# A change to a kernel

A Trainium2 kernel in raw Bass. Each change is traced through the code before it is run; then its result is given, and at the end why.

## The inputs

From the reference program:

~~~python
D_MODEL = 1024
BATCH = 1
SEQ = 256
DEPTH = 1
D_CONV = D_MODEL
CONV_WIDTH = 31
N_HEADS = 8
HEAD_DIM = 64
V_DIM = 2 * HEAD_DIM
ROT_DIM = HEAD_DIM // 4
ROPE_THETA = 500000.0
Q_BLOCK = 128
QK_W = N_HEADS * 2 * HEAD_DIM
V_W = N_HEADS * V_DIM
N_EXPERTS = 32
TOP_K = 4
D_FF = D_MODEL
SWIGLU_ALPHA = 1.702
SWIGLU_LIMIT = 7.0
EPS = 1e-6
IN_COLS = 2 * D_CONV + 2 * QK_W + V_W + 2 * D_MODEL
kernel_name = 'hybrid_conformer_diffattn_moe_block'
_drawn_inputs = setup_inputs
def setup_inputs(seed: int = 0) -> dict:
    key = jax.random.key(seed)
    ks = jax.random.split(key, 32)
    f32 = jnp.float32
    L = DEPTH
    def nrm(k, shape, scale):
        return jax.random.normal(k, shape, f32) * scale
    return {
        'x': nrm(ks[0], (BATCH, SEQ, D_MODEL), 1.0),
        'c': nrm(ks[1], (BATCH, D_MODEL), 1.0),
        'positions': (jnp.arange(SEQ, dtype=jnp.int32)[None, :]
                      + jax.random.randint(ks[2], (BATCH, 1), 0, 1024, dtype=jnp.int32)),
        'w_ada': nrm(ks[3], (L, D_MODEL, 6 * D_MODEL), 0.5 * D_MODEL ** -0.5),
        'b_ada': nrm(ks[4], (L, 6 * D_MODEL), 0.02),
        'norm1_g': 1.0 + nrm(ks[5], (L, D_MODEL), 0.1),
        'w_in': nrm(ks[6], (L, D_MODEL, IN_COLS), D_MODEL ** -0.5),
        'conv_w': nrm(ks[7], (L, CONV_WIDTH, D_CONV), CONV_WIDTH ** -0.5),
        'conv_b': nrm(ks[8], (L, D_CONV), 0.02),
        'conv_ln_g': 1.0 + nrm(ks[9], (L, D_CONV), 0.1),
        'conv_ln_b': nrm(ks[10], (L, D_CONV), 0.02),
        'w_conv_out': nrm(ks[11], (L, D_CONV, D_MODEL), D_CONV ** -0.5),
        'b_conv_out': nrm(ks[12], (L, D_MODEL), 0.02),
        'q_norm_g': 1.0 + nrm(ks[13], (L, HEAD_DIM), 0.1),
        'k_norm_g': 1.0 + nrm(ks[14], (L, HEAD_DIM), 0.1),
        'lambda_q1': nrm(ks[15], (L, HEAD_DIM), 0.1),
        'lambda_k1': nrm(ks[16], (L, HEAD_DIM), 0.1),
        'lambda_q2': nrm(ks[17], (L, HEAD_DIM), 0.1),
        'lambda_k2': nrm(ks[18], (L, HEAD_DIM), 0.1),
        'subln_g': 1.0 + nrm(ks[19], (L, V_DIM), 0.1),
        'w_attn_out': nrm(ks[20], (L, V_W, D_MODEL), V_W ** -0.5),
        'b_gate': nrm(ks[21], (L, 2 * D_MODEL), 0.02),
        'w_o': nrm(ks[22], (L, D_MODEL, D_MODEL), D_MODEL ** -0.5),
        'norm2_g': 1.0 + nrm(ks[23], (L, D_MODEL), 0.1),
        'w_router': nrm(ks[24], (L, D_MODEL, N_EXPERTS), D_MODEL ** -0.5),
        'b_router': nrm(ks[25], (L, N_EXPERTS), 0.01),
        'w_up': nrm(ks[26], (L, N_EXPERTS, D_MODEL, 2 * D_FF), D_MODEL ** -0.5),
        'b_up': nrm(ks[27], (L, N_EXPERTS, 2 * D_FF), 0.02),
        'w_down': nrm(ks[28], (L, N_EXPERTS, D_FF, D_MODEL), D_FF ** -0.5),
        'b_down': nrm(ks[29], (L, N_EXPERTS, D_MODEL), 0.02),
    }
def setup_inputs(seed=0):
    import zlib
    import numpy as np
    out = dict(_drawn_inputs(seed))
    spreads = {}
    factors = {'conv_b': 6.231,
     'conv_ln_g': 3.539,
     'conv_ln_b': 8.0,
     'b_conv_out': 6.887,
     'q_norm_g': 4.637,
     'k_norm_g': 5.349,
     'lambda_q1': 6.327,
     'lambda_k1': 8.0,
     'lambda_q2': 6.476,
     'lambda_k2': 8.0,
     'subln_g': 2.964,
     'b_gate': 8.0,
     'b_router': 4.571,
     'b_up': 8.0,
     'b_down': 8.0}
    for name, (base, spread) in spreads.items():
        noise = np.random.default_rng([zlib.crc32(name.encode()), seed]).standard_normal(out[name].shape)
        drawn = base * np.exp(spread * noise) if base else spread * noise
        out[name] = __import__('jax').numpy.asarray(drawn.astype(out[name].dtype))
    for name, factor in factors.items():
        out[name] = (out[name] * factor).astype(out[name].dtype)
    return out
~~~

## The kernel

This version passes the check below. Parts that the changes do not touch are left out, as marked.

~~~python
import math
from contextlib import ExitStack
import concourse.bass as bass
from concourse import mybir
F32 = mybir.dt.float32
BF16 = mybir.dt.bfloat16
I32 = mybir.dt.int32
U32 = mybir.dt.uint32
ALU = mybir.AluOpType
ACT = mybir.ActivationFunctionType
AX = mybir.AxisListType.X
P = 128
T = 256
TT = T // P
D = 1024
KD = D // P
NB = 512
HEADS = 8
HD = 64
VD = 128
ROT = 16
HALF = ROT // 2
THETA = 500000.0
TAPS = 31
PAD = TAPS - 1
EXPERTS = 32
TOPK = 4
SLOTS = 32
UCOLS = 64
GROUPS = P // SLOTS
CHUNKS = 6
EPS = 1e-6
PARTS = 5
MEAN_AT, VAR_AT = 2, 4
ALPHA = 1.702
LIMIT = 7.0
LAM_INIT = 0.2
SUBLN = 1.0 - LAM_INIT
BLOCKF = KD * NB
RING = 6
NSLOT = 12
GATE_SLOT, VALUE_SLOT, HEAD_SLOT, CONV_SLOT, SMALL_SLOT, ROW_SLOT = 6, 7, 8, 9, 10, 11
SLOT_ORDER = (HEAD_SLOT, 0, VALUE_SLOT, 1, ROW_SLOT, 2, 3, CONV_SLOT, GATE_SLOT, 4, 5, SMALL_SLOT)
AHEAD = NSLOT // CHUNKS
DGE_SCRATCH = 256
MOD_AT = 5
MASKED = -1e30
ROUTED = 4096.0
TWO_PI = 6.283185307179586
TWO_PI_HI = 6.28125
TWO_PI_MID = 0.0019350051879882812
TWO_PI_LO = 3.0199159819567e-07
ROUND = 12582912.0
PI_F = 3.1415925
def build(nc, x, c, positions, w_ada, b_ada, norm1_g, w_in, conv_w, conv_b, conv_ln_g, conv_ln_b,
# ... lines 56 to 58 left out
    with ctx:
        def sb(name, shape, dt=F32):
            return ctx.enter_context(nc.sbuf_tensor(name, shape, dt))
        def sem(name):
            return ctx.enter_context(nc.semaphore(name))
        W = sb("weights", [P, NSLOT * BLOCKF])
        def slot(i, a=0, b=BLOCKF):
            return W[:, BLOCKF * i + a:BLOCKF * i + b]
# ... lines 67 to 71 left out
        unit_ends = sb("unit_ends", [1, EXPERTS], I32)
# ... lines 73 to 79 left out
        def small(shape, dt=F32):
            nonlocal carved
            size = math.prod(shape[1:])
            width = (size + 1) // 2 if dt == BF16 else size
            flat = W[0:shape[0], BLOCKF * SMALL_SLOT + carved:BLOCKF * SMALL_SLOT + carved + width]
            carved += width
            assert carved <= BLOCKF
            flat = flat if dt == F32 else flat.bitcast(dt)
            if len(shape) == 2:
                return flat
            names = "abc"[:len(shape) - 1]
            return flat.rearrange(f"p ({' '.join(names)}) -> p {' '.join(names)}", **dict(zip(names, shape[1:])))
# ... lines 92 to 111 left out
        x1T = buf_d
# ... lines 113 to 202 left out
        PS = [ctx.enter_context(nc.psum_tensor(f"bank{i}", [P, NB], F32)) for i in range(8)]
        UP, GX, DOWN, TR = PS[0], PS[1], PS[2], PS[3]
        Y = PS[4:8]
        blk_full = [sem(f"blk_full{i}") for i in range(RING)]
        w_full = [sem(f"w_full{i}") for i in range(NSLOT)]
        chunk_used = [sem(f"chunk{j}_used") for j in range(CHUNKS)]
# ... lines 209 to 214 left out
        place_ready, ends_ready, r0_ready, r0_sum = (sem(n) for n in ("place_ready", "ends_ready", "r0_ready", "r0_sum"))
# ... lines 216 to 220 left out
        bank_full = [sem(f"bank_full{i}") for i in range(4)]
        bank_free = [sem(f"bank_free{i}") for i in range(4)]
        glu_sig, qk_ready, rope_ready, rope_arg = (sem(n) for n in ("glu_sig", "qk_ready", "rope_ready", "rope_arg"))
        act_step, dve_step, x_ssq = sem("act_step"), sem("dve_step"), sem("x_ssq")
        sc_full, s_max, exp_done, pa_ready, o_ready = (
            sem(n) for n in ("sc_full", "s_max", "exp_done", "pa_ready", "o_ready"))
        on_ready, lam_arg = (
            sem(n) for n in ("on_ready", "lam_arg"))
        conv_done, csq_ready, ln_ready, sw_sig, sw_lin, swish_ready = (
            sem(n) for n in ("conv_done", "csq_ready", "ln_ready", "sw_sig", "sw_lin", "swish_ready"))
        gate_ready, mixed, h_sq, h_rms, ws_ready, b2_done, pos0_ready = (
            sem(n) for n in ("gate_ready", "mixed", "h_sq", "h_rms", "ws_ready", "b2_done", "pos0_ready"))
        lg_ready, tw_ready, routed_ready, comb_ready, m_ready, oh_ready, units_ready = (
            sem(n) for n in ("lg_ready", "tw_ready", "routed_ready", "comb_ready", "m_ready",
                             "oh_ready", "units_ready"))
        mod_ready, ebias_ready, conv_sum, tables_kept, mod_summed, last_rows, in_cols2 = (
            sem(n) for n in ("mod_ready", "ebias_ready", "conv_sum", "tables_kept", "mod_summed", "last_rows", "in_cols2"))
        pick_ready, pickw_ready, sel_ready, gathered, xs_ready, xt_done, xm_ready, cmb_ready = (
            sem(n) for n in ("pick_ready", "pickw_ready", "sel_ready", "gathered", "xs_ready", "xt_done", "xm_ready", "cmb_ready"))
        glu_ready, sg_ready, act_ready, t_done, actT_ready, oe_ready, combined = (
            sem(n) for n in ("glu_ready", "sg_ready", "act_ready", "t_done", "actT_ready", "oe_ready", "combined"))
        UP_DONE, DOWN_DONE = chunk_used[3], chunk_used[5]
        out_left, out_right, stored, u_step = sem("out_left"), sem("out_right"), sem("stored"), sem("u_step")
        def block_of(w, col):
            return w[0, :, col:col + NB].rearrange("(k p) n -> p k n", p=P)
        def ada_block(col, i):
            return w_ada[0, :, col:col + 4 * NB].rearrange("(p k) n -> p k n", k=KD)[:, 2 * i:2 * i + 2, :]
        FIRST_ADA, FIRST_CONV = (0, 2, 3, 5), (1, 4)
        blocks = [None] * RING
        CONV0 = RING - 2
        for i in (2, 3):
            blocks.append(w_in[0, :, 0:2 * D].rearrange("(k p) (h n) -> p k h n", p=P, h=2)[:, :, :, T * i:T * i + T])
        ADA0 = [len(blocks), 0]
        blocks += [ada_block(4 * NB, i) for i in range(4)]
        QK0 = len(blocks)
# ... lines 256 to 268 left out
        SHIFT = (RING - len(blocks)) % RING
        def place(n):
            return (n + SHIFT) % RING
        def blk(n, k=KD):
            return W[:, place(n) * BLOCKF:(place(n) + 1) * BLOCKF].rearrange("p (k n) -> p k n", k=k)
        def first_ada(i, m):
            n, col = FIRST_ADA[i], D * m + T * i
            return (n, blk(n)[:, :, T * m:T * m + T], w_ada[0, :, col:col + T].rearrange("(p k) n -> p k n", k=KD))
        def first_conv(i):
            return blk(FIRST_CONV[i // 2], 8)[:, 4 * (i % 2):4 * (i % 2) + 4, :].rearrange("p (k h) n -> p k h n", h=2)
        def parts_of(n):
            return 0 if n in FIRST_CONV else 2 if n < CONV0 + 4 else 1
        loads_before = [sum(parts_of(m) for m in range(n + 1) if place(m) == place(n)) for n in range(len(blocks))]
        used = {}
        def used_by(n, use):
            used[n] = (bank_full[use % 4], use // 4 + 1)
        def chunk_slot(e, j):
            return (CHUNKS * e + j) % NSLOT
        def chunk_landed(e, j):
            return 16 * ((CHUNKS * e + j) // NSLOT + 1)
        def wslot(e, j):
            return slot(SLOT_ORDER[chunk_slot(e, j)])
        def up_chunk(e, g):
            return wslot(e, g).rearrange("p (r n) -> p r n", r=2)
        def down_chunk(e, h):
            return wslot(e, 4 + h).rearrange("p (g r n) -> p g r n", g=2, r=2)
        def up_group(flat, g):
            return flat.rearrange("p (h c b q) -> p h b c q", h=2, b=2, q=4)[:, g // 2, g % 2, :, :]
# ... lines 297 to 316 left out
        CONV_USE = use_of["conv", 4] - 4
        QK_USE = use_of["qk", 0]
        V_USE = [use_of["v", i] for i in range(4)]
        QKT_USE = use_of["qkT", 0]
        ADA_USE = [use_of["ada", 0], use_of["ada", 1]]
        YC_USE = [use_of["y_conv", i] for i in range(4)]
        OT_USE = use_of["oT", 0]
        YA_USE = use_of["y_attn", 0]
        WO_USE = use_of["w_o", 0]
        M2T_USE = [use_of["mod2T", i] for i in range(2)]
        X1T_USE = [use_of["x1T", i] for i in range(4)]
        LGT_USE, LG_USE, RK_USE, GA_USE, END_USE, CT_USE = (
# ... lines 329 to 331 left out
        MEAN_USE, VAR_USE = use_of["mean", 0], use_of["var", 0]
        def gate_use(h):
            return use_of["gate", h]
        def aT_use(h):
            return use_of["aT", h]
        def o_use(h):
            return use_of["o", h]
# ... lines 339 to 356 left out
        def bank(use):
            return PS[use % 4]
        def conv_bank(k):
            return PS[4 + k] if k < 4 else bank(CONV_USE + k)
        def full(eng, use):
            eng.wait_ge(bank_full[use % 4], use // 4 + 1)
        def freed(eng, use):
            eng.wait_ge(bank_free[use % 4], use // 4 + 1)
        def fill(pe, use):
            if use >= 4:
                pe.wait_ge(bank_free[use % 4], use // 4)
        def out_quarter(q):
            return out[0, :, T * q:T * q + T].rearrange("(t p) n -> p t n", p=P)
        block = ctx.enter_context(nc.Block())
        @block.sync
        def _(sp):
            sp.dma_start(cT[:], c.rearrange("b (p k) -> p (b k)", k=KD)).then_inc(in_c, 16)
            sp.dma_start(x_tok[:], x[0].rearrange("(t p) d -> p t d", p=P)).then_inc(in_x, 16)
            for i in range(4):
                for m in range(2):
                    n, dst, src = first_ada(i, m)
                    sp.dma_start(dst, src).then_inc(blk_full[place(n)], 16)
                if i == 0:
                    sp.wait_ge(zeroed, 1)
# ... lines 381 to 384 left out
                for h in range(2):
                    src = w_in[0, T * i:T * i + T, D * h:D * h + NB].rearrange("(k p) n -> p k n", p=P)
                    sp.dma_start(first_conv(i)[:, :, h, :], src).then_inc(conv_in[i], 16)
            def load_chunk(e, j):
                if j < 4:
                    src = w_up[0, e, 2 * P * j:2 * P * j + 2 * P, :].rearrange("(p r) n -> p (r n)", r=2)
                    dst = wslot(e, j)
                else:
                    src = w_down[0, e, NB * (j - 4):NB * (j - 4) + NB, :].rearrange("(p r) n -> p (r n)", r=4)
                    dst = wslot(e, j)
                if (e, j) == (EXPERTS - 1, CHUNKS - 1):
                    sp.dma_start(dst[:, 0:2 * D], src[:, 0:2 * D]).then_inc(w_full[chunk_slot(e, j)], 16)
                    sp.dma_start(dst[:, 2 * D:4 * D], src[:, 2 * D:4 * D]).then_inc(last_rows, 16)
                else:
                    sp.dma_start(dst, src).then_inc(w_full[chunk_slot(e, j)], 16)
            def load_bias(piece):
                src = b_up[0, :, D * piece:D * piece + D] if piece < 2 else b_down[0]
                for q in range(3):
                    sp.dma_start(ebias_in[piece][32 * q:32 * q + 32, :], src).then_inc(in_eb[piece], 16)
            for n, src in enumerate(blocks):
                if n < RING:
# ... lines 406 to 414 left out
                for half in range(parts_of(n)):
                    pair = parts_of(n) == 2
                    sp.dma_start(dst[:, :, T * half:T * half + T] if pair else dst,
                                 src[:, :, half, :] if pair else src).then_inc(blk_full[place(n)], 16)
            sp.wait_ge(*used[COUT0])
            load_chunk(0, 1)
# ... lines 421 to 424 left out
            sp.wait_ge(mod_ready, 16 * 12)
            full(sp, M2T_USE[1])
            sp.wait_ge(ebias_ready, 3 * PARTS)
            load_chunk(0, 4)
# ... lines 429 to 431 left out
            load_chunk(1, 0)
            full(sp, YA_USE + 3)
            load_chunk(1, 1)
            sp.wait_ge(mixed, 4)
            load_chunk(1, 2)
            for i in range(2):
                sp.wait_ge(*used[WO0 + i])
                load_chunk(1, 3 + i)
            full(sp, RK_USE)
            sp.wait_ge(comb_ready, 1)
            load_chunk(1, 5)
            sp.wait_ge(ends_ready, 1)
            for e in range(EXPERTS - AHEAD):
                end = sp.value_load(unit_ends[0:1, e:e + 1], min_val=e + 1, max_val=UCOLS - 1)
                for j in range(CHUNKS):
                    sp.wait_ge(chunk_used[j], end)
                    load_chunk(e + AHEAD, j)
            for q in (0, 1):
                sp.wait_ge(out_left, q + 1)
                sp.dma_start(out_quarter(q), x_tok[:, :, T * q:T * q + T]).then_inc(stored, 16)
            sp.wait_ge(stored, 16 * 2 * TT)
        @block.gpsimd
        def _(pool):
            g = nc.gpsimd
            n = 0
            def step(ins):
                nonlocal n
                n += 1
                ins.then_inc(made, 1)
                pool.wait_ge(made, n)
# ... lines 462 to 494 left out
            def part(ins, sem_, n):
                ins.then_inc(sem_, 1)
                pool.wait_ge(sem_, n)
            def parts(dst, src, sem_, n):
                part(g.tensor_copy(dst[0:96, :], src[0:96, :]), sem_, n + 1)
                part(g.tensor_tensor(src[0:96, :], src[0:96, :], dst[0:96, :], ALU.subtract), sem_, n + 2)
                for q in (1, 2):
                    rows = slice(32 * q, 32 * q + 32)
                    part(g.tensor_copy(dst[rows, :], src[rows, :]), sem_, n + 2 + q)
                part(g.tensor_tensor(dst[64:96, :], src[64:96, :], dst[64:96, :], ALU.subtract), sem_, n + PARTS)
# ... lines 505 to 523 left out
        MADE = 1 + 1 + 1 + 1 + 2 + 1 + 2 * TT + 2 + 3 + 2 + (1 + 2) + 1 + 1 + HALF + 1
        @block.scalar
        def _(act_e):
            s = nc.scalar
            def load(dst, src, into):
                act_e.dma_start(dst, src).then_inc(into, 16)
            act_e.wait_ge(in_c, 16)
            s.activation(c_sig[:], cT[:], ACT.Sigmoid).then_inc(act_step, 1)
# ... lines 532 to 562 left out
            def glu_gate(k):
                if k < 4:
                    act_e.wait_ge(lo_full, k + 1)
                else:
                    full(act_e, CONV_USE + k)
                    act_e.wait_ge(lo_free, k - 3)
                s.activation(sg_conv[:, k % 4, :], conv_bank(k)[:, T:2 * T], ACT.Sigmoid).then_inc(glu_sig, 1)
# ... lines 570 to 594 left out
            for i in range(4):
                full(act_e, V_USE[i])
                s.copy(v_tok[:, i % 2, NB * (i // 2):NB * (i // 2) + NB], bank(V_USE[i])[:, :]).then_inc(
                    bank_free[V_USE[i] % 4], 1)
            for i in range(8):
# ... lines 600 to 604 left out
            def keep_aT(h):
                use = aT_use(h)
                full(act_e, use)
                s.copy(aT[:], bank(use)[:, 0:384]).then_inc(bank_free[use % 4], 1)
            def attended(h):
                freed(act_e, o_use(h))
                for tt in range(TT):
                    if h:
                        act_e.wait_ge(o_ready, 2 * h + tt - 1)
                    s.activation(qk_junk[:, P * tt:P * tt + P], o_tok[:, tt, VD * h:VD * h + VD], ACT.Square,
                                 accum_out=ssq[:, tt * 8 + h:tt * 8 + h + 1]).then_inc(o_ready, 1)
# ... lines 616 to 644 left out
            def open_gates(i):
                s.activation(gates[:, KD * i:KD * i + KD, :], gates[:, KD * i:KD * i + KD, :], ACT.Sigmoid).then_inc(gate_ready, 1)
# ... lines 647 to 666 left out
            def square(tt, half):
                freed(act_e, WO_USE + 2 * tt + half)
                if tt or half:
                    act_e.wait_ge(h_sq, 2 * tt + half)
                s.activation(junk, x_tok[:, tt, NB * half:NB * half + NB], ACT.Square,
                             accum_out=h_ss[:, half, tt:tt + 1]).then_inc(h_sq, 1)
            def keep_x1T(i):
                tt, half = i // 2, i % 2
                full(act_e, X1T_USE[i])
                s.copy(x1T[:, 4 * half:4 * half + 4, P * tt:P * tt + P],
                       bank(X1T_USE[i])[:, :].rearrange("p (k t) -> p k t", k=4)).then_inc(bank_free[X1T_USE[i] % 4], 1)
            s.activation(c_sig[:, 0:1], eps[:], ACT.Sqrt)
            for i in range(3):
                square(i // 2, i % 2)
            for i in range(3):
                keep_x1T(i)
            square(1, 1)
            act_e.wait_ge(h_rms, 1)
            act_e.wait_ge(h_sq, 4)
            for tt in range(TT):
                s.activation(rstd2[:, tt:tt + 1], h_ss[:, 1, tt:tt + 1], ACT.Sqrt, scale=1.0 / D,
                             bias=h_bias[:, tt:tt + 1]).then_inc(h_rms, 1)
            full(act_e, LGT_USE)
            s.copy(lgT_sb, bank(LGT_USE)[:, 0:T]).then_inc(bank_free[LGT_USE % 4], 1)
            act_e.wait_ge(lg_ready, 1)
            for tt in range(TT):
                s.activation(tw[:, TOPK * tt:TOPK * tt + TOPK], top[:, tt, 0:TOPK], ACT.Exp, bias=top_neg[:, tt:tt + 1],
                             accum_out=tsum[:, tt:tt + 1]).then_inc(tw_ready, 1)
                s.activation(ex[:, tt, :], lg[:, tt, :], ACT.Exp, bias=top_neg[:, tt:tt + 1]).then_inc(tw_ready, 1)
            act_e.wait_ge(gathered, 1)
            s.copy(xg, GX[:, 0:T]).then_inc(xs_ready, 1)
            full(act_e, CT_USE)
            s.copy(combT, bank(CT_USE)[0:EXPERTS, 0:T]).then_inc(bank_free[CT_USE % 4], 1)
            act_e.wait_ge(ends_ready, 1)
            count = act_e.value_load(unit_ends[0:1, EXPERTS - 1:EXPERTS], min_val=EXPERTS, max_val=UCOLS - 1)
            with act_e.Fori(0, count) as u:
                act_e.wait_ge(glu_ready, u + 1)
                s.activation(sg, glu, ACT.Sigmoid, scale=ALPHA).then_inc(sg_ready, 1)
                act_e.wait_ge(gathered, u + 2)
                s.copy(xg, GX[:, 0:T]).then_inc(xs_ready, 1)
                act_e.wait_ge(t_done, u + 1)
                s.copy(actT, TR[:, 0:T].rearrange("p (r s) -> p r s", r=2)).then_inc(actT_ready, 1)
                s.copy(Cmb, TR[:, T:2 * T]).then_inc(cmb_ready, 1)
            for q in (2, 3):
                act_e.wait_ge(combined, q + 1)
                s.copy(x_tok[:, :, T * q:T * q + T], Y[q].rearrange("p (t n) -> p t n", t=TT)).then_inc(out_right, 1)
                act_e.wait_ge(out_right, q - 1)
                act_e.dma_start(out_quarter(q), x_tok[:, :, T * q:T * q + T]).then_inc(stored, 16)
        @block.vector
        def _(dve):
            v = nc.vector
            n = 0
            def step(ins):
                nonlocal n
                n += 1
                ins.then_inc(dve_step, 1)
                dve.wait_ge(dve_step, n)
# ... lines 724 to 757 left out
            def ada_row(gi):
                use = ADA_USE[gi]
                dve.wait_ge(in_rows2, 128)
                full(dve, use)
                bias = modrow2[:, 1, :] if gi else ada_bias[:, 1, :]
                v.tensor_tensor(modrow2[:, gi, :], bank(use)[:, :], bias, ALU.add).then_inc(bank_free[use % 4], 1)
            def mod_product(k):
                w, seen = (blk(ADA0[1] + j // 2, 2)[:, j % 2, :] for j in (k, max(k - 1, 0)))
                if k % 2 == 0:
                    dve.wait_ge(blk_full[place(ADA0[1] + k // 2)], 16 * loads_before[ADA0[1] + k // 2])
                if k:
                    dve.wait_ge(mod_summed, k)
                    ins = v.scalar_tensor_tensor(w, w, c_act[:, k, 0:1], seen, ALU.mult, ALU.add)
                else:
                    ins = v.tensor_scalar(w, w, c_act[:, 0, 0:1], None, ALU.mult)
                ins.then_inc(mod_summed, 1)
            def glu_tile(k):
                dve.wait_ge(glu_sig, k + 1)
                v.tensor_tensor(u_conv[:, k, PAD:PAD + T], conv_bank(k)[:, 0:T], sg_conv[:, k % 4, :],
                                ALU.mult).then_inc(lo_free if k < 4 else bank_free[(CONV_USE + k) % 4], 1)
            def tap(k, w):
                at = KD * w + k
                return convw[:, at:at + 1]
            def conv(pair, w0, w1):
# ... lines 782 to 789 left out
                for w in range(w0, w1):
                    for k in tiles:
# ... lines 792 to 794 left out
                        else:
                            dve.wait_ge(dve_step, n if w == w0 or (w == TAPS - 1 and k == tiles[1]) else n - 1)
                            ins = v.scalar_tensor_tensor(acc, u_conv[:, k, w:w + T], tap(k, w), acc,
                                                         ALU.mult, ALU.add)
# ... lines 799 to 880 left out
            def columns(gi, first):
                return bank(M2T_USE[gi])[:, :].rearrange("p (h r q z) -> p q h r z", h=2, r=2, q=4)[:, first:first + 2, :, :, 0]
# ... lines 883 to 887 left out
            def keep_o(h):
                use = o_use(h)
                if h == 0:
                    full(dve, QKT_USE + 7)
                full(dve, use)
                v.tensor_copy(o_tok[:, :, VD * h:VD * h + VD],
                              bank(use)[:, 0:2 * VD].rearrange("p (t e) -> p t e", t=2)).then_inc(bank_free[use % 4], 1)
# ... lines 895 to 942 left out
            def mix_conv(i):
                full(dve, YC_USE[i])
                for j in range(2):
                    k = 2 * i + j
                    ins = v.scalar_tensor_tensor(gates[:, k, :], bank(YC_USE[i])[:, T * j:T * j + T], cols[:, 56 + k:57 + k],
                                                 gates[:, k, :], ALU.add, ALU.mult)
                ins.then_inc(bank_free[YC_USE[i] % 4], 1)
# ... lines 950 to 975 left out
            for i in range(4):
                use = YA_USE + i
                full(dve, use)
                m = gates[:, 2 * i:2 * i + 2, :]
                ga = gates[:, KD + 2 * i:KD + 2 * i + 2, :]
# ... lines 981 to 984 left out
            def add_branch(tt, half):
                use = WO_USE + 2 * tt + half
                cs = slice(NB * half, NB * half + NB)
                full(dve, use)
                step(v.tensor_tensor(bank(use)[:, :], bank(use)[:, :], gate1[:, cs], ALU.mult))
                v.tensor_tensor(x_tok[:, tt, cs], x_tok[:, tt, cs], bank(use)[:, :], ALU.add).then_inc(bank_free[use % 4], 1)
            for i in range(3):
                add_branch(i // 2, i % 2)
            dve.wait_ge(h_sq, 3)
            v.tensor_scalar(h_bias[:], h_ss[:, 0, :], 1.0 / D, EPS, ALU.mult, ALU.add).then_inc(h_rms, 1)
            step(v.tensor_copy(area_k[:, 2128:2128 + KD], mod2[:, 1, :]))
            step(v.tensor_copy(area_k[:, 2128 + KD:2128 + 2 * KD], mod2[:, 0, :]))
            add_branch(1, 1)
            full(dve, X1T_USE[3])
            v.tensor_copy(x1T[:, 4:8, P:2 * P], bank(X1T_USE[3])[:, :].rearrange("p (k t) -> p k t", k=4)).then_inc(
                bank_free[X1T_USE[3] % 4], 1)
            dve.wait_ge(h_rms, 1 + TT)
            step(v.reciprocal(rstd2, rstd2))
            dve.wait_ge(place_ready, 1)
            v.tensor_copy(sel, esum[0:3 * EXPERTS, 0:1].to_broadcast([3 * EXPERTS, SLOTS])).then_inc(sel_ready, 1)
            dve.wait_ge(b2_done, 1)
            step(v.tensor_copy(b2[:], bank(RK_USE)[:, T + EXPERTS:T + 2 * EXPERTS]))
            full(dve, LG_USE)
            for tt in range(TT):
                ins = v.scalar_tensor_tensor(lg[:, tt, :], bank(LG_USE)[:, EXPERTS * tt:EXPERTS * tt + EXPERTS], rstd2[:, tt:tt + 1],
                                             b2[:], ALU.mult, ALU.add)
            ins.then_inc(bank_free[LG_USE % 4], 1)
# ... lines 1012 to 1046 left out
            full(dve, END_USE)
            v.tensor_copy(unit_ends[:], bank(END_USE)[0:1, 32:32 + EXPERTS]).then_inc(ends_ready, 1)
            v.tensor_copy(ecol[:, 3:5], bank(END_USE)[0:3 * EXPERTS, 0:2]).then_inc(bank_free[END_USE % 4], 1)
            freed(dve, END_USE)
            dve.wait_ge(ends_ready, 1)
            step(v.tensor_scalar(u_end, late_iota, ecol[:, 3:4], None, ALU.is_ge))
            step(v.scalar_tensor_tensor(onehot, late_iota, ecol[:, 4:5], u_end, ALU.is_ge, ALU.subtract))
            v.tensor_copy(onehot_b, onehot).then_inc(oh_ready, 1)
            v.scalar_tensor_tensor(ubase, late_iota[e, :], ecol[e, 4:5], onehot[e, :], ALU.subtract, ALU.mult).then_inc(oh_ready, 1)
            def apply_mod(link, at, done):
                seen = GX[:, T:2 * T].rearrange("p (r g s) -> p r g s", r=2, g=GROUPS)
                to = xgT.rearrange("p r (g s) -> p r g s", g=GROUPS)
                link(v.tensor_tensor(to, seen, xg_scale.unsqueeze(3).to_broadcast([P, 2, GROUPS, SLOTS]), ALU.mult), at)
                v.tensor_tensor(to, to, xg_shift.unsqueeze(3).to_broadcast([P, 2, GROUPS, SLOTS]), ALU.add).then_inc(done, 1)
# ... lines 1061 to 1063 left out
            b = units_bank
            v.tensor_copy(upos, b[:, 0:TT * UCOLS].rearrange("p (t u) -> p t u", t=TT)).then_inc(units_ready, 1)
            v.tensor_copy(uwt, b[:, 128:128 + TT * UCOLS].rearrange("p (t u) -> p t u", t=TT)).then_inc(units_ready, 1)
            dve.wait_ge(units_ready, 2)
            def make_pick(u):
                for tt in range(TT):
                    ins = v.tensor_scalar(pick[:, tt, :], place_s[:, 0, :], upos[:, tt, bass.ds(u, 1)], rstd2[:, tt:tt + 1],
                                          ALU.is_equal, ALU.mult)
                ins.then_inc(pick_ready, 1)
            def make_sel(u):
                v.tensor_copy(sel, onehot[:, bass.ds(u, 1)].to_broadcast([3 * EXPERTS, SLOTS])).then_inc(sel_ready, 1)
            count = dve.value_load(unit_ends[0:1, EXPERTS - 1:EXPERTS], min_val=EXPERTS, max_val=UCOLS - 1)
            PER_UNIT = 3
            with dve.Fori(0, count) as u:
                def link(ins, k):
                    ins.then_inc(u_step, 1)
                    dve.wait_ge(u_step, u * PER_UNIT + k)
# ... lines 1081 to 1105 left out
        def _(pe):
            t = nc.tensor
            def wait_block(n):
                pe.wait_ge(blk_full[place(n)], 16 * loads_before[n])
            def ada_rows(use, n0, i):
                wait_block(n0 + i)
                for k in (2 * i, 2 * i + 1):
                    for gi in range(4):
                        ins = t.matmul(bank(use)[32 * gi:32 * gi + 32, :], c_act[:, k, :], blk(n0 + i, 2)[:, k % 2, NB * gi:NB * gi + NB],
                                       start=(k == 0), stop=(k == KD - 1))
                ins.then_inc(*((ada_done, 1) if i < 3 else (bank_full[use % 4], 1)))
            def mod_row(i):
                if i:
                    pe.wait_ge(mod1_ready, i)
                wait_block(FIRST_ADA[i])
                for k in range(KD):
                    for gi in range(4):
                        ins = t.matmul(PS[0][32 * gi:32 * gi + 32, 0:P], c_act[:, k, :], blk(FIRST_ADA[i])[:, k, P * gi:P * gi + P],
                                       start=(k == 0), stop=(k == KD - 1))
                ins.then_inc(row_done, 1)
            def mod_col(i):
                pe.wait_ge(row_kept, i + 1)
                t.transpose(PS[0][:, P:2 * P], modrow[:, P * i:P * i + P], ident[:]).then_inc(col_done, 1)
            def turn_x(i):
                for odd in range(2):
                    for j in range(2):
                        k = 4 * i + 2 * j + odd
                        for tt in range(TT):
                            ins = t.transpose(PS[2 + odd][:, T * j + P * tt:T * j + P * tt + P], h1[:, tt, P * k:P * k + P], ident[:])
                    ins.then_inc(xT_done, 1)
            def conv_rows(i, tiles, halves=(0, 1)):
                for k in tiles:
                    for half in halves:
                        for kk in range(2):
                            ins = t.matmul(PS[4 + k][:, T * half:T * half + T], first_conv(i)[:, kk, half, P * k:P * k + P],
                                           h1T[:, 2 * i + kk, :], start=False, stop=True,
                                           skip_group_check=True)
                    if i == 3:
                        ins.then_inc(lo_full, 1)
                    elif k == 3 and halves[-1] == 1:
                        ins.then_inc(quarter_done, 1)
# ... lines 1147 to 1196 left out
            def proj(use, lhsT, tt, n):
                fill(pe, use)
                for k in range(KD):
                    ins = t.matmul(bank(use)[:, :], lhsT[:, k, P * tt:P * tt + P], blk(n)[:, k, :],
                                   start=(k == 0), stop=(k == KD - 1))
                ins.then_inc(bank_full[use % 4], 1)
            def channels(use, n, c, j, rhs):
                at = P * (2 * c + j)
                for k in range(KD):
                    ins = t.matmul(bank(use)[:, T * j:T * j + T], blk(n)[:, k, at:at + P], rhs[:, k, :],
                                   start=(k == 0), stop=(k == KD - 1))
                if j == 1:
                    ins.then_inc(bank_full[use % 4], 1)
# ... lines 1210 to 1216 left out
            def value(i):
                if i % 2 == 0:
                    wait_block(V0 + i // 2)
                proj(V_USE[i], h1T, i % 2, V0 + i // 2)
            for i in range(4):
                value(i)
            def turn_rows(gi):
                use = M2T_USE[gi]
                fill(pe, use)
                freed(pe, ADA_USE[gi])
                for h in range(2):
                    for r in range(2):
                        ins = t.transpose(bank(use)[:, P * (2 * h + r):P * (2 * h + r) + P],
                                          modrow2[:, gi, T * h:T * h + T].rearrange("p (c r) -> p r c", r=2)[:, r, :], ident[:])
                ins.then_inc(bank_full[use % 4], 1)
            def sum_rows():
                use = ADA_USE[1]
                fill(pe, use)
                pe.wait_ge(mod_summed, KD)
                total = blk(ADA0[1] + 3, 2)[:, 1, :]
                for gi in range(4):
                    ins = t.matmul(bank(use)[32 * gi:32 * gi + 32, :], ones[:, 0:32], total[:, NB * gi:NB * gi + NB],
                                   start=True, stop=True)
                ins.then_inc(bank_full[use % 4], 1)
            turn_rows(0)
            for i in range(8):
# ... lines 1243 to 1245 left out
                col = 2 * (i % 4)
                pe.wait_ge(qk_ready, 16 if i >= 4 else 8)
                for hh in range(2):
                    for tt in range(TT):
# ... lines 1250 to 1252 left out
            def turn(h):
                use = aT_use(h)
                fill(pe, use)
                pe.wait_ge(pa_ready, h + 1)
                for k in range(3):
                    ins = t.transpose(bank(use)[:, P * k:P * k + P], pa[:, P * k:P * k + P], ident[:])
                ins.then_inc(bank_full[use % 4], 1)
            def attend(h):
                use = aT_use(h)
                fill(pe, o_use(h))
                pe.wait_ge(bank_free[use % 4], use // 4 + 1)
                vh = v_tok[:, :, VD * h:VD * h + VD]
                use = o_use(h)
                o = bank(use)
                t.matmul(o[:, 0:VD], aT[:, 0:P], vh[:, 0, :], start=True, stop=True)
                t.matmul(o[:, VD:2 * VD], aT[:, P:2 * P], vh[:, 0, :], start=True, stop=False)
                t.matmul(o[:, VD:2 * VD], aT[:, 2 * P:3 * P], vh[:, 1, :], start=False, stop=True).then_inc(
                    bank_full[use % 4], 1)
# ... lines 1271 to 1308 left out
            def conv_out(i):
                if i % 2 == 0:
                    wait_block(COUT0 + i // 2)
                fill(pe, YC_USE[i])
                for j in range(2):
                    channels(YC_USE[i], COUT0 + i // 2, i % 2, j, conv_acc)
# ... lines 1315 to 1352 left out
            def turn_x1(i):
                use, tt, half = X1T_USE[i], i // 2, i % 2
                fill(pe, use)
                for j in range(4):
                    kk, r = 2 * half + j // 2, j % 2
                    ins = t.transpose(bank(use)[:, P * j:P * j + P],
                                      x_tok[:, tt, T * kk:T * kk + T].rearrange("p (c r) -> p r c", r=2)[:, r, :], ident[:])
                ins.then_inc(bank_full[use % 4], 1)
            def seed(q):
                t.matmul(Y[q].rearrange("p (t n) -> p t n", t=TT), ident[:], x_tok[:, :, T * q:T * q + T], start=True, stop=True,
                         skip_group_check=True)
            for i in range(4):
                turn_x1(i)
            seed(0)
            fill(pe, LGT_USE)
            for i in range(4):
                freed(pe, X1T_USE[i])
            pe.wait_ge(ws_ready, 2)
            for r in range(2):
                for g in range(GROUPS):
                    ins = t.matmul(bank(LGT_USE)[EXPERTS * g:EXPERTS * g + EXPERTS, 0:T], wr[:, 2 * g + r, :], x1T[:, 2 * g + r, :],
                                   start=(r == 0), stop=(r == 1))
            ins.then_inc(bank_full[LGT_USE % 4], 1)
            fill(pe, RK_USE)
            t.matmul(bank(RK_USE)[:, T + EXPERTS:T + 2 * EXPERTS], ones[:], wr_sum[:], start=True, stop=True).then_inc(b2_done, 1)
            fill(pe, LG_USE)
            freed(pe, LGT_USE)
            for tt in range(TT):
                ins = t.matmul(bank(LG_USE)[:, EXPERTS * tt:EXPERTS * tt + EXPERTS], lgT_sb[:, P * tt:P * tt + P], esum[:],
                               start=True, stop=True)
            ins.then_inc(bank_full[LG_USE % 4], 1)
            seed(1)
            freed(pe, LG_USE)
            pe.wait_ge(r0_ready, 1)
            for j in range(TT):
                for tt in range(j + 1):
                    ins = t.matmul(bank(LG_USE)[:, P + j:P + j + 1], upper[:, tt, P * j:P * j + P], routed0[:, tt:tt + 1],
                                   start=(tt == 0), stop=(tt == j))
            ins.then_inc(r0_sum, 1)
            seed(2)
            seed(3)
            pe.wait_ge(routed_ready, 1)
            b = bank(RK_USE)
            for tt in range(TT):
                t.matmul(b[0:EXPERTS, T:T + 1], routed[:, tt, :], ones_b[:, 0:1], start=(tt == 0), stop=(tt == TT - 1))
            for tt in range(TT):
                ins = t.matmul(b[0:EXPERTS, 0:T], routed[:, tt, :], upper[:, tt, :], start=(tt == 0), stop=(tt == TT - 1))
            ins.then_inc(bank_full[RK_USE % 4], 1)
            def gather():
                for tt in range(TT):
                    for g in range(GROUPS):
                        ins = t.matmul(GX[SLOTS * g:SLOTS * g + SLOTS, 0:T], pick[:, tt, :], x_tok[:, tt, T * g:T * g + T],
                                       start=(tt == 0), stop=(tt == TT - 1))
                ins.then_inc(gathered, 1)
            def transpose_halves(bank_, at, src):
                for r in range(2):
                    ins = t.transpose(bank_[:, at + P * r:at + P * r + P], src.rearrange("p (c r) -> p r c", r=2)[:, r, :], ident[:])
                return ins
            def combine(done=None):
                for tt in range(TT):
                    for q in range(GROUPS):
                        rows = slice(SLOTS * q, SLOTS * q + SLOTS)
                        ins = t.matmul(Y[q][:, T * tt:T * tt + T], Cmb[rows, P * tt:P * tt + P], oe[rows, :], start=False,
                                       stop=True, skip_group_check=True)
                        if done is not None and tt == TT - 1:
                            ins.then_inc(done, 1)
            def bias_rows(bank_, width, rows):
                for g in range(GROUPS):
                    t.matmul(bank_[SLOTS * g:SLOTS * g + SLOTS, 0:width], sel, rows(g), start=True, stop=False)
            def up_bias(g):
                return up_group(ebias[:, 0:2 * D], g)
            def down_bias(g):
                return ebias[:, 2 * D + T * g:2 * D + T * g + T]
# ... lines 1426 to 1432 left out
            for i in range(2):
                t.matmul(bank(END_USE)[0:3 * EXPERTS, i:i + 1], late_tri[:, i, :, :].rearrange("p a b -> p (a b)"), m_col[:, 0:1],
                         start=True, stop=True)
            t.matmul(bank(END_USE)[0:1, 32:32 + EXPERTS], m_col[:, 0:1], late_tri[:, 0, 0, :],
                     start=True, stop=True).then_inc(bank_full[END_USE % 4], 1)
            pe.wait_ge(xs_ready, 1)
            transpose_halves(GX, T, xg).then_inc(xt_done, 1)
            pe.wait_ge(comb_ready, 1)
            fill(pe, CT_USE)
            for tt in range(TT):
                ins = t.transpose(bank(CT_USE)[0:EXPERTS, P * tt:P * tt + P], comb[:, tt, :], ident[:])
            ins.then_inc(bank_full[CT_USE % 4], 1)
            pe.wait_ge(oh_ready, 2)
            freed(pe, END_USE)
            b = units_bank
            t.matmul(b[:, 0:TT * UCOLS].rearrange("p (t u) -> p t u", t=TT), late_down,
                     ubase.unsqueeze(1).to_broadcast([EXPERTS, TT, UCOLS]), start=True, stop=False)
            for tt in range(TT):
                t.matmul(b[:, UCOLS * tt:UCOLS * tt + UCOLS], rankT[:, P * tt:P * tt + P], onehot_b[e, :], start=False,
                         stop=(tt == TT - 1))
            freed(pe, CT_USE)
            for tt in range(TT):
                ins = t.matmul(b[:, P + UCOLS * tt:P + UCOLS * tt + UCOLS], combT[:, P * tt:P * tt + P], onehot[e, :],
                               start=True, stop=True)
            ins.then_inc(units_full, 1)
            pe.wait_ge(ebias_ready, 3 * PARTS)
            pe.wait_ge(ends_ready, 1)
            def unit(e, u):
                pe.wait_ge(xm_ready, u + 1)
                pe.wait_ge(sel_ready, u + 1)
                bias_rows(UP, NB, up_bias)
                for j in range(4):
                    w = up_chunk(e, j)
                    pe.wait_ge(w_full[chunk_slot(e, j)], chunk_landed(e, j))
                    for r in range(2):
                        for g in range(GROUPS):
                            ins = t.matmul(UP[SLOTS * g:SLOTS * g + SLOTS, :], xgT[:, r, SLOTS * j:SLOTS * j + SLOTS],
                                           up_group(w[:, r, :], g), start=False, stop=(j == 3 and r == 1))
                    ins.then_inc(chunk_used[j], 1)
                pe.wait_ge(oe_ready, u + 1)
                pe.wait_ge(cmb_ready, u + 1)
                combine()
                pe.wait_ge(units_ready, 2)
                bias_rows(DOWN, T, down_bias)
                pe.wait_ge(pick_ready, u + 2)
                gather()
                pe.wait_ge(pickw_ready, u + 1)
                for tt in range(TT):
                    t.transpose(TR[:, T + P * tt:T + P * tt + P], pickw[:, tt, :], ident[:])
                pe.wait_ge(act_ready, u + 1)
                transpose_halves(TR, 0, act).then_inc(t_done, 1)
                pe.wait_ge(xs_ready, u + 2)
                transpose_halves(GX, T, xg).then_inc(xt_done, 1)
                pe.wait_ge(actT_ready, u + 1)
                for h in range(2):
                    w = down_chunk(e, h)
                    pe.wait_ge(w_full[chunk_slot(e, 4 + h)], chunk_landed(e, 4 + h))
                    for g in range(2):
                        if (e, h, g) == (EXPERTS - 1, 1, 1):
                            pe.wait_ge(last_rows, 16)
                        at = SLOTS * (2 * h + g)
                        for r in range(2):
                            for q in range(GROUPS):
                                rows = slice(SLOTS * q, SLOTS * q + SLOTS)
                                ins = t.matmul(DOWN[rows, 0:T], actT[:, r, at:at + SLOTS], w[:, g, r, T * q:T * q + T],
                                               start=False, stop=(h == 1 and g == 1 and r == 1))
                    ins.then_inc(chunk_used[4 + h], 1)
            begin = 0
            for e in range(EXPERTS):
                end = pe.value_load(unit_ends[0:1, e:e + 1], min_val=e + 1, max_val=UCOLS - 1)
                with pe.Fori(begin, end) as u:
                    unit(e, u)
                begin = end
            pe.wait_ge(xm_ready, begin + 1)
            pe.wait_ge(cmb_ready, begin + 1)
            pe.wait_ge(oe_ready, begin + 1)
            combine(combined)
_INS = ['x', 'c', 'positions', 'w_ada', 'b_ada', 'norm1_g', 'w_in', 'conv_w', 'conv_b', 'conv_ln_g', 'conv_ln_b',
        'w_conv_out', 'b_conv_out', 'q_norm_g', 'k_norm_g', 'lambda_q1', 'lambda_k1', 'lambda_q2', 'lambda_k2',
        'subln_g', 'w_attn_out', 'b_gate', 'w_o', 'norm2_g', 'w_router', 'b_router', 'w_up', 'b_up', 'w_down', 'b_down']
def kernel(**inputs):
    import numpy as _np
# ... lines 1515 to 1518 left out
    for name in _INS:
        a = _np.ascontiguousarray(inputs[name])
        arrays[f"in_{name}"] = a
        args.append(nc.dram_tensor(f"in_{name}", a.shape, mybir.dt.from_np(a.dtype), kind="ExternalInput").ap())
    args.append(nc.dram_tensor("out_0", (1, T, D), F32, kind="ExternalOutput").ap())
# ... lines 1524 to 1527 left out
~~~

## The check

Each version is built for the chip and then run in the instruction-level simulator with its race detector on. The run must end, and the outputs must be finite and agree with the reference within bounds. A version can fail by a data race, a semaphore race, a deadlock, NaN or inf, wrong values, a read of memory that it has not written, or a refusal by the build. The simulator fills memory that was never written with NaN and refuses most reads of bytes that still belong to an earlier tile.

## Change 1, to the kernel above

~~~diff
--- before.py
+++ after.py
@@ -240,6 +240,7 @@
         glu_ready, sg_ready, act_ready, t_done, actT_ready, oe_ready, combined = (
             sem(n) for n in ("glu_ready", "sg_ready", "act_ready", "t_done", "actT_ready", "oe_ready", "combined"))
         UP_DONE, DOWN_DONE = chunk_used[3], chunk_used[5]
+        half_used, half_in, x1_half = sem("half_used"), sem("half_in"), sem("x1_half")
         out_left, out_right, stored, u_step = sem("out_left"), sem("out_right"), sem("stored"), sem("u_step")
         def block_of(w, col):
             return w[0, :, col:col + NB].rearrange("(k p) n -> p k n", p=P)
@@ -444,6 +445,13 @@
             for e in range(EXPERTS - AHEAD):
                 end = sp.value_load(unit_ends[0:1, e:e + 1], min_val=e + 1, max_val=UCOLS - 1)
                 for j in range(CHUNKS):
+                    if (e, j) == (0, 0):
+                        sp.wait_ge(half_used, end)
+                        src = w_up[0, AHEAD, 0:2 * P, :].rearrange("(p r) n -> p r n", r=2)
+                        sp.dma_start(up_chunk(AHEAD, 0)[:, 0, :], src[:, 0, :]).then_inc(half_in, 16)
+                        sp.wait_ge(chunk_used[0], end)
+                        sp.dma_start(up_chunk(AHEAD, 0)[:, 1, :], src[:, 1, :]).then_inc(w_full[chunk_slot(AHEAD, 0)], 16)
+                        continue
                     sp.wait_ge(chunk_used[j], end)
                     load_chunk(e + AHEAD, j)
             for q in (0, 1):
@@ -680,6 +688,8 @@
                 square(i // 2, i % 2)
             for i in range(3):
                 keep_x1T(i)
+            full(act_e, X1T_USE[3])
+            s.copy(x1T[:, 6:8, P:2 * P], bank(X1T_USE[3])[:, T:2 * T].rearrange("p (k t) -> p k t", k=2)).then_inc(x1_half, 1)
             square(1, 1)
             act_e.wait_ge(h_rms, 1)
             act_e.wait_ge(h_sq, 4)
@@ -996,7 +1006,7 @@
             step(v.tensor_copy(area_k[:, 2128 + KD:2128 + 2 * KD], mod2[:, 0, :]))
             add_branch(1, 1)
             full(dve, X1T_USE[3])
-            v.tensor_copy(x1T[:, 4:8, P:2 * P], bank(X1T_USE[3])[:, :].rearrange("p (k t) -> p k t", k=4)).then_inc(
+            v.tensor_copy(x1T[:, 4:6, P:2 * P], bank(X1T_USE[3])[:, 0:T].rearrange("p (k t) -> p k t", k=2)).then_inc(
                 bank_free[X1T_USE[3] % 4], 1)
             dve.wait_ge(h_rms, 1 + TT)
             step(v.reciprocal(rstd2, rstd2))
@@ -1367,6 +1377,7 @@
             fill(pe, LGT_USE)
             for i in range(4):
                 freed(pe, X1T_USE[i])
+            pe.wait_ge(x1_half, 1)
             pe.wait_ge(ws_ready, 2)
             for r in range(2):
                 for g in range(GROUPS):
@@ -1390,7 +1401,6 @@
                                    start=(tt == 0), stop=(tt == j))
             ins.then_inc(r0_sum, 1)
             seed(2)
-            seed(3)
             pe.wait_ge(routed_ready, 1)
             b = bank(RK_USE)
             for tt in range(TT):
@@ -1442,6 +1452,9 @@
             for tt in range(TT):
                 ins = t.transpose(bank(CT_USE)[0:EXPERTS, P * tt:P * tt + P], comb[:, tt, :], ident[:])
             ins.then_inc(bank_full[CT_USE % 4], 1)
+            seed(3)
+            pe.wait_ge(ends_ready, 1)
+            first_end = pe.value_load(unit_ends[0:1, 0:1], min_val=1, max_val=UCOLS - 1)
             pe.wait_ge(oh_ready, 2)
             freed(pe, END_USE)
             b = units_bank
@@ -1456,7 +1469,6 @@
                                start=True, stop=True)
             ins.then_inc(units_full, 1)
             pe.wait_ge(ebias_ready, 3 * PARTS)
-            pe.wait_ge(ends_ready, 1)
             def unit(e, u):
                 pe.wait_ge(xm_ready, u + 1)
                 pe.wait_ge(sel_ready, u + 1)
@@ -1464,10 +1476,14 @@
                 for j in range(4):
                     w = up_chunk(e, j)
                     pe.wait_ge(w_full[chunk_slot(e, j)], chunk_landed(e, j))
+                    if (e, j) == (AHEAD, 0):
+                        pe.wait_ge(half_in, 16)
                     for r in range(2):
                         for g in range(GROUPS):
                             ins = t.matmul(UP[SLOTS * g:SLOTS * g + SLOTS, :], xgT[:, r, SLOTS * j:SLOTS * j + SLOTS],
                                            up_group(w[:, r, :], g), start=False, stop=(j == 3 and r == 1))
+                        if (e, j, r) == (0, 0, 0):
+                            ins.then_inc(half_used, 1)
                     ins.then_inc(chunk_used[j], 1)
                 pe.wait_ge(oe_ready, u + 1)
                 pe.wait_ge(cmb_ready, u + 1)
@@ -1499,7 +1515,7 @@
                     ins.then_inc(chunk_used[4 + h], 1)
             begin = 0
             for e in range(EXPERTS):
-                end = pe.value_load(unit_ends[0:1, e:e + 1], min_val=e + 1, max_val=UCOLS - 1)
+                end = pe.value_load(unit_ends[0:1, e:e + 1], min_val=e + 1, max_val=UCOLS - 1) if e else first_end
                 with pe.Fori(begin, end) as u:
                     unit(e, u)
                 begin = end
~~~

### Trace

1. Hunks in order.
- H1: new semaphores `half_used`, `half_in`, `x1_half`.
- H2 (SP): for (e, j) = (0, 0) the load of chunk (2, 0) becomes two DMAs. Half r=0 follows `half_used` and increments `half_in`. Half r=1 follows `chunk_used[0]` and increments `w_full[chunk_slot(2, 0)]`.
- H3 (ScalarE): new copy of `bank(X1T_USE[3])[:, T:2*T]` into `x1T[:, 6:8, P:2P]`, incrementing `x1_half`.
- H4 (VectorE): the copy out of the same bank shrinks to columns `0:T`, into `x1T[:, 4:6, P:2P]`. It still increments `bank_free`.
- H5 (PE): `wait_ge(x1_half, 1)` before the logits matmuls.
- H6/H7 (PE): `seed(3)` (bank Y[3] = PS[7]) moves behind the CT transposes. The `ends_ready` wait and a `value_load` into `first_end` follow it.
- H8: the later `ends_ready` wait is removed.
- H9 (PE unit): a `half_in` wait for (2, 0), and a `half_used` increment at (0, 0, r=0).
- H10: e = 0 uses `first_end`.

2. H2, shapes and slots. AHEAD = 12 // 6 = 2. chunk_slot(2, 0) = 12 % 12 = 0 = chunk_slot(0, 0), so the new DMAs overwrite the slot that expert 0 reads. The slot holds 8·512 = 4096 floats; `up_chunk` views it as [128, 2, 2048]. The source `w_up[0, 2, 0:256, :]` as "(p r) n -> p r n" is [128, 2, 2048] as well, so each half is [128, 2048] on both sides. The original `(r n)` flat layout puts r=0 in 0:2048 and r=1 in 2048:4096, which is the same placement. Both are plain fp32 DMAs from SP into SBUF.

3. H2/H9, write after read. Can the r=0 DMA overwrite bytes that expert 0 still reads? In `unit(0, u)` at j=0, r=0, four matmuls read `w[:, 0, :]`, and the last (g=3) now carries `then_inc(half_used, 1)`. Expert 0 runs u = 0..end−1, so `half_used` reaches `end` only after its last r=0 group. With end = 1, unit 0 brings it to 1. With end = 3, three units bring it to 3. No other expert increments it. The Trainium skill, PSUM — Partial Sum Buffer, states that matmuls start and complete in program order, so g=3 covers g=0..2. The r=1 matmuls read only 2048:4096, and that DMA still waits for `chunk_used[0] >= end`. Each instruction carries one increment: after the r loop `ins` is the r=1, g=3 matmul. Both overwrites are ordered.

4. H9, read after write. chunk_landed(2, 0) = 16·(12 // 12 + 1) = 32. `w_full[0]` gets 16 from chunk (0, 0) and 16 from the r=1 half, which makes 32. Chunk (4, 0) brings it to 48 = 16·(24 // 12 + 1), unchanged. The r=0 half has its own semaphore with one DMA, and PE waits `half_in >= 16` before the matmuls of (2, 0). Later units of expert 2 pass that wait again at once. No count is met by the wrong increment.

5. H3/H4, coverage. `turn_x1(3)` has tt=1, half=1 and writes four 128-column transposes, j = 0..3, into the whole bank, 512 fp32 on all 128 partitions. VectorE takes columns 0:256 as k = 4, 5. ScalarE takes 256:512 as k = 6, 7. Together they reproduce the old `x1T[:, 4:8, P:2P]`. PE reads `x1T` after `freed(pe, X1T_USE[i])` for i = 0..3 and `wait_ge(x1_half, 1)`, so the data dependency is closed. ScalarE may read PSUM, and an fp32 read at byte 1024 is aligned.

6. H3/H4, the bank. Do the two readers of `bank(X1T_USE[3])` overlap in time?
- VectorE order: `add_branch(1, 1)`, `full(dve, X1T_USE[3])`, `tensor_copy` of 0:T.
- ScalarE order: `keep_x1T(0..2)`, `full(act_e, X1T_USE[3])`, `s.copy` of T:2T.
- Both `full` calls wait for the same value, `bank_full[use % 4] >= use // 4 + 1`, posted by the last transpose of `turn_x1(3)`. That one increment releases both engines.
- ScalarE has no `freed(act_e, X1T_USE[3])` before its copy. Its earlier waits, in `square(0..2)` and `keep_x1T(0..2)`, concern other uses.
- VectorE does not wait on `x1_half`; only PE does. Its next wait, `h_rms >= 1 + TT`, comes after its copy. The wait on `h_sq >= 3` before it covers only the squares, which precede ScalarE's copy.

Nothing orders the two reads in either direction. The Trainium skill, PSUM — Partial Sum Buffer, states that two different engines on one bank × quadrant at once raise a collision, a ScalarE read with a VectorE read included, and whether or not the columns are disjoint. Both copies span partitions 0–127, so all four quadrants are shared. In the passing version each X1T use had a single reader: ScalarE for i = 0..2, VectorE for i = 3. This is a PSUM bank conflict, unordered on every schedule.

7. Reuse of that bank. `bank_free[X1T_USE[3] % 4]` now signals only VectorE's half. Could PE write the bank while ScalarE still reads? After `turn_x1(3)` PE issues `seed(0)` into PS[4], then only waits up to `wait_ge(x1_half, 1)`. All of PE's later matmuls, the LGT, RK and LG ones included, come after that wait, so the overwrite is ordered. A cycle is also absent. `turn_x1(3)` needs `fill`, that is the release of use `X1T_USE[3] − 4`, which does not depend on `square(1, 1)` in the printed lines. ScalarE's new wait therefore ends before `square(1, 1)` runs.

8. H6/H7, `seed(3)`. It has `start=True` and writes all of PS[7] from `x_tok[:, :, 768:1024]`. The first `combine()` adds into Y[3] with `start=False` inside `unit`, later in PE order. `x_tok` is next written at the tail, after `combined`. The definition of `units_bank` and PE lines 1426–1432 are left out, so whether either touches PS[7] is not shown.

9. H7/H8/H10, `ends_ready`. VectorE increments it right after `full(dve, END_USE)`, which PE posts before the CT transposes. The VectorE lines ahead of it (1012–1046) are left out. PE already waited `oh_ready >= 2` at this spot, and that comes later in VectorE order than `ends_ready`, so the earlier wait adds no cycle. Every `value_load` of `unit_ends` on PE stays behind the wait. `min_val=1` equals e + 1 for e = 0, and `first_end` feeds `Fori(0, end)` and then `begin` as before.

10. Weighing. The split DMA, its semaphore counts, the data coverage and the moved waits all close on quoted lines. The fault that remains is step 6: ScalarE and VectorE read one PSUM bank, released by the same `bank_full` increment, with no wait between them. It lies before the router, ahead of all the other changed code that runs in the expert loop. The values in the simulator would be right. A pass would follow only if read-against-read conflicts on a bank went unreported. The expected outcome is a reported PSUM bank conflict, counted as a data race.

Verdict before the run: it fails with a data race (chance of passing: 17 in 100).

### Result

The version failed with a data race.

~~~text
PsumBankConflict: PSUM bank conflict (core 0): Activation READ(bank1) and the earlier DVE READ(bank1) both use PSUM bank 1, partitions 0-31, and nothing orders them: the earlier instruction is DVE instruction #519 and engine Activation is only synchronized with DVE instructions through #518.
Prior Instruction I-2338 : DVE TensorCopy wait:S[bank_full1]>=19 out=[dt.float32@buf_d_set+1152:[[2048, 128], [256, 2], [1, 128]]] in=[dt.float32@bank1_set:[[512, 128], [1, 256]]]  update:S[bank_free1]++1
Current Instruction I-1269 : ACT TensorCopy wait:S[bank_full1]>=19 out=[dt.float32@buf_d_set+1664:[[2048, 128], [256, 2], [1, 128]]] in=[dt.float32@bank1_set+256:[[512, 128], [1, 256]]]  update:S[x1_half]++1
~~~

## Trying a fix

Step 6 found it: I-2338 is VectorE's `x1T[:, 4:6]` copy (DVE #519), I-1269 ScalarE's `x1T[:, 6:8]` copy, both released by `bank_full1` at 19. The existing `bank_free` increment on #519 supplies the missing order if ScalarE waits for it.

~~~diff
--- before.py
+++ after.py
@@ -690,4 +690,5 @@
                 keep_x1T(i)
             full(act_e, X1T_USE[3])
+            freed(act_e, X1T_USE[3])
             s.copy(x1T[:, 6:8, P:2 * P], bank(X1T_USE[3])[:, T:2 * T].rearrange("p (k t) -> p k t", k=2)).then_inc(x1_half, 1)
             square(1, 1)
~~~

`freed` holds ScalarE until #519 completes. VectorE reaches that copy needing `h_sq` only at 3, already posted by ScalarE, so no cycle forms. Any later release of this bank would follow PE's `x1_half` wait, hence the new wait, so no later increment can race with it. Remaining risk lies in the left-out lines around moved `seed(3)` and in the split load, which the first fault may have hidden; both look sound, so a pass is likely. Chance of passing: 89 in 100.

The patched version passed the check.

The run confirms that the wait on `bank_free` orders the two reads without a deadlock; the patched version was not run on a chip. It cures the fault, since ScalarE's read starts only after VectorE's has completed. It gives up the overlap of the two copies, and `square(1, 1)` now also follows VectorE's copy. The split load and the moved `seed(3)` passed with the rest, but no run tested either alone.

## Why change 1 failed

The deciding rule comes from the Trainium skill, PSUM — Partial Sum Buffer: two engines may not access one bank × quadrant at once, even when both read and the columns are disjoint. Before the change VectorE was the one reader of that use, so no order was needed. A chip would be harmed whenever the copies overlap: that page reports status 1004 and wrong read data (not run on a chip).

The trace in hindsight. Step 6 decided it and holds. The trace named no second fault. The patched version keeps the split DMA, the moved `seed(3)` and the earlier `ends_ready` wait, so the doubts of steps 8 and 9 are settled for the simulator only. Step 10's doubt, whether read against read is reported, is settled: it is. Left-out lines carried step 4 (the load of chunk (0, 0)), step 7 (which use is `X1T_USE[3] − 4`), and steps 8 and 9. Step 10's "values in the simulator would be right" was not tested on the failing version.

To carry over. When the evacuation of one PSUM bank is split by columns between ScalarE and VectorE, check that a wait, direct or through a chain of other waits, puts one copy after the other's completion. A shared wait on the producer's semaphore releases both at once, and copies of disjoint columns in the same bank × quadrant still collide if they overlap in time.
